# A change to a kernel

A Trainium2 kernel in Tile. Each change is traced through the code before it is run; then its result is given, and at the end why.

## The inputs

From the reference program:

~~~python
D_MODEL = 1024
BATCH = 1
SEQ = 1024
DEPTH = 2
N_A_LAYERS = DEPTH // 2
N_B_LAYERS = DEPTH - N_A_LAYERS
RET_HEADS = 4
RET_QK_DIM = 256
RET_V_DIM = 512
RET_WIDTH = RET_HEADS * RET_V_DIM
RET_QK_WIDTH = RET_HEADS * RET_QK_DIM
RET_CHUNK = 128
ROPE_BASE = 10000.0
SB_HEADS = 8
SB_QK_DIM = 128
SB_V_DIM = 256
SB_QK_WIDTH = SB_HEADS * SB_QK_DIM
SB_WIDTH = SB_HEADS * SB_V_DIM
SB_BLOCK = 128
EPS = 1e-6
kernel_name = "yoco_retention_stickbreaking_hybrid"
_drawn_inputs = setup_inputs
def setup_inputs(seed: int = 0) -> dict:
    key = jax.random.key(seed)
    ks = jax.random.split(key, 12)
    d = D_MODEL
    ret_in_cols = 2 * RET_QK_WIDTH + 2 * RET_WIDTH
    sb_in_cols = SB_QK_WIDTH + SB_WIDTH
    kv_cols = SB_QK_WIDTH + SB_WIDTH
    def gain(k, shape):
        return 1.0 + 0.02 * jax.random.normal(k, shape, jnp.float32)
    def dense(k, shape, fan_in):
        return jax.random.normal(k, shape, jnp.float32) * (fan_in ** -0.5)
    return {
        "x": jax.random.normal(ks[0], (BATCH, SEQ, d), jnp.float32),
        "ret_norm_pre": gain(ks[1], (N_A_LAYERS, d)),
        "ret_w_in": dense(ks[2], (N_A_LAYERS, d, ret_in_cols), d),
        "ret_w_out": dense(ks[3], (N_A_LAYERS, RET_WIDTH, d), RET_WIDTH),
        "ret_norm_post": gain(ks[4], (N_A_LAYERS, d)),
        "kv_norm": gain(ks[5], (d,)),
        "w_kv": dense(ks[6], (d, kv_cols), d),
        "sb_norm_pre": gain(ks[7], (N_B_LAYERS, d)),
        "sb_w_in": dense(ks[8], (N_B_LAYERS, d, sb_in_cols), d),
        "sb_w_out": dense(ks[9], (N_B_LAYERS, SB_WIDTH, d), SB_WIDTH),
        "sb_norm_post": gain(ks[10], (N_B_LAYERS, d)),
    }
def setup_inputs(seed=0):
    import zlib
    import numpy as np
    out = dict(_drawn_inputs(seed))
    spreads = {}
    factors = {'ret_norm_post': 3.309, 'kv_norm': 4.223, 'sb_norm_pre': 4.375, 'sb_norm_post': 5.052}
    for name, (base, spread) in spreads.items():
        noise = np.random.default_rng([zlib.crc32(name.encode()), seed]).standard_normal(out[name].shape)
        drawn = base * np.exp(spread * noise) if base else spread * noise
        out[name] = __import__('jax').numpy.asarray(drawn.astype(out[name].dtype))
    for name, factor in factors.items():
        out[name] = (out[name] * factor).astype(out[name].dtype)
    return out
~~~

## The kernel

This version passes the check below.

~~~python
import math
from contextlib import ExitStack
import numpy as np
import concourse.bass as bass
import concourse.tile as tile
from concourse import mybir
from concourse._compat import with_exitstack
F32 = mybir.dt.float32
F32R = mybir.dt.float32r
AF = mybir.ActivationFunctionType
ALU = mybir.AluOpType
D = 1024
SEQ = 1024
HT = 512
NH = 4
QK = 256
VD = 512
NPAIR = 4
EPS = 1e-6
GAMMA = [math.exp(math.log1p(-(2.0 ** (-5.0 - h)))) for h in range(NH)]
SKEW = 2
LEAD = 2
QSCALE = 1.0 / math.sqrt(128.0)
G_PRE, G_POST, G_KV, G_SB, G_SBPOST = range(5)
@with_exitstack
def trunk(ctx, tc, xT, wts, gains, trig, ident_in, cols, out):
    nc = tc.nc
    sb = ctx.enter_context(tc.tile_pool(name="sb", bufs=1))
    ps = ctx.enter_context(tc.tile_pool(name="ps", bufs=1, space=bass.MemoryType.PSUM))
    dr = ctx.enter_context(tc.tile_pool(name="dr", bufs=1, space=bass.MemoryType.DRAM))
    BUFS = dict(xh=8, tab=2, wraw=6, whl=3, S=2, qk=1, v=4, vo=4, oT=1, A=5, sgn=2, AT=3,
                ko=2, sg=4, f2=6, acc=2, small=24, col=8, sc0=1, sc1=1, sc2=1, sc3=1, ma=2, mb=2, z=2, o=2)
    cnt = [0]
    def S(tag, shape, dt=F32):
        cnt[0] += 1
        return sb.tile([128] + list(shape), dt, tag=tag, name=f"{tag}{cnt[0]}", bufs=BUFS[tag])
    def PS(tag):
        cnt[0] += 1
        return ps.tile([128, 512], F32, tag=tag, name=f"p{tag}{cnt[0]}", bufs=BUFS[tag])
    def DRAM(name, dt):
        return dr.tile([128, 1024], dt, tag=name, name=name)
    def hl(tag):
        return S(tag, [2, 512], F32R)
    def f32(ap):
        return ap.bitcast(F32)
    def dma(dst, src, eng=nc.sync):
        eng.dma_start(dst.bitcast(F32), src.bitcast(F32))
    keep = tc.keep_in_program_order
    V, A_, G, MM = nc.vector, nc.scalar, nc.gpsimd, nc.tensor.matmul
    gn = sb.tile([128, 48], F32, name="gn")
    dma(gn[:, 0:40], gains)
    cc = sb.tile([128, 32], F32, name="cc")
    mhalf = sb.tile([128, 8], F32, name="mhalf")
    V.memset(mhalf[:], -0.5)
    warm = sb.tile([128, 8], F32, name="warm")
    A_.activation(warm[:], mhalf[:], AF.Sigmoid)
    ident = sb.tile([128, 128], F32, name="ident")
    identr = sb.tile([128, 128], F32R, name="identr")
    onesr = sb.tile([128, 128], F32R, name="onesr")
    ones = sb.tile([128, 128], F32, name="ones")
    V.memset(ones[:], 1.0)
    banks4 = ("ma", "ma", "mb", "mb")
    def late_constants():
        dma(ident[:], ident_in)
        dma(cc[:], cols)
        V.tensor_copy(identr[:], ident[:])
        V.tensor_copy(onesr[:], ones[:])
    def gcol(which, c):
        return gn[:, which * 8 + c:which * 8 + c + 1]
    def unit(idx, gain=None):
        w = S("whl", [2, 1024], F32R)
        for c in range(2):
            o = 512 * c
            raw = S("wraw", [512])
            dma(raw[:], wts[idx, :, o:o + 512])
            if c and not gain:
                hi, lo = w[:, 0, o:o + 512], w[:, 1, o:o + 512]
                A_.activation(hi, raw[:], AF.Copy)
                A_.activation(lo, f32(hi), AF.Copy, scale=-1.0)
                G.dma_start(lo, wts[idx, :, o:o + 512], accum_op=ALU.add)
                continue
            for a, b, g in [(p[0] - o, p[1] - o, p[2]) for p in gain if o <= p[0] < o + 512] if gain else [(0, 512, None)]:
                split((w[:, 0, o + a:o + b], w[:, 1, o + a:o + b]), raw[:, a:b], g)
        return w
    def mm3(p, lh, ll, rh, rl, start, stop, goes_on=False):
        kw = dict(skip_group_check=True) if goes_on else {}
        MM(p, lh, rh, start=start, stop=False, **kw)
        MM(p, lh, rl, start=False, stop=False, **kw)
        MM(p, ll, rh, start=False, stop=stop, **kw)
    class Chunks(list):
        def __init__(self, chunks, pre=None):
            super().__init__(chunks)
            self.pre = pre
        def __getitem__(self, i):
            x = super().__getitem__(i)
            return Chunks(x, None if i.start else self.pre) if isinstance(i, slice) else x
        def __add__(self, other):
            turn = self[-2]
            def both():
                other.pre()
                turn()
            return Chunks(list(self)[:-2] + [both, self[-1]] + list(other), self.pre)
    def ahead(n, make):
        box = {}
        def get(u):
            if u < n and u not in box:
                box[u] = make(u)
            return box.get(u)
        return get
    def proj(base, xh, typ, evac, gain=None):
        box = {}
        get = ahead(4, lambda kk: unit(base + kk, gain(kk) if gain else None))
        def chunk(j):
            kk, half, c = j // 4, j // 2 % 2, j % 2
            i = 2 * kk + c
            if j == 0:
                box["b"] = [PS(n) for n in banks4]
            w, x, banks = get(kk), xh[i], box["b"]
            if j % 4 == LEAD:
                get(kk + 1)
            for b in (2 * half, 2 * half + 1):
                bl = slice(128 * b, 128 * b + 128)
                if typ == "N":
                    n = slice(512 * c + 128 * b, 512 * c + 128 * b + 128)
                    mm3(banks[b][:], w[:, 0, n], w[:, 1, n], x[:, 0, :], x[:, 1, :], i == 0, i == 7)
                else:
                    n = slice(512 * c, 512 * c + 512)
                    mm3(banks[b][:], x[:, 0, bl], x[:, 1, bl], w[:, 0, n], w[:, 1, n], i == 0, i == 7)
            if j >= 12 and c:
                evac(2 * half, banks)
        return Chunks([lambda j=j: chunk(j) for j in range(16)], lambda: get(0))
    def outproj(base, oT, y_d, first, acc=None, tags=None):
        box = {}
        get = ahead(4, lambda ng: unit(base + ng))
        def sum_so_far(c):
            y = S("f2", [512])
            if not first:
                dma(y[:], y_d[c])
            return y
        sums = ahead(8, sum_so_far)
        def chunk(j):
            c, half = divmod(j, 2)
            ng, b = divmod(c, 2)
            w = get(ng)
            if j % 4 == LEAD:
                get(ng + 1)
            if half == 0:
                box["p"] = PS(tags[c % 4] if tags and c < 4 else banks4[c % 4])
                sums(c)
                if not first:
                    sums(c + 1)
                    sums(c + 2)
            p, y = box["p"], sums(c)
            for e in (2 * half, 2 * half + 1):
                n = slice(256 * e + 128 * b, 256 * e + 128 * b + 128)
                mm3(p[:], w[:, 0, n], w[:, 1, n], oT()[e][:, 0, :], oT()[e][:, 1, :], e == 0, e == 3)
            if half == 0:
                return
            if first:
                A_.activation(y[:], p[:], AF.Copy)
            else:
                V.tensor_tensor(y[:], p[:], y[:], ALU.add)
            dma(y_d[c], y[:])
            if acc is not None:
                sumsq(acc, y[:], c)
        return Chunks([lambda j=j: chunk(j) for j in range(16)], lambda: get(0))
    def merge(main, *sides, nxt=None):
        done = [0] * len(sides)
        for i, m in enumerate(main):
            if nxt and nxt.pre and i == len(main) - 2:
                nxt.pre()
            m()
            for k, (steps, lead, tail) in enumerate(sides):
                n = len(main) - lead - tail
                upto = min(len(steps), len(steps) * max(0, i + 1 - lead) // n)
                while done[k] < upto:
                    steps[done[k]]()
                    done[k] += 1
    def sumsq(acc, src, c):
        if c == 0:
            acc.append(S("acc", [512]))
            A_.activation(acc[0][:], src, AF.Square)
        else:
            t = S("f2", [512])
            A_.activation(t[:], src, AF.Square)
            G.tensor_tensor(acc[0][:], acc[0][:], t[:], ALU.add)
    def rstd_col(acc):
        p = PS("z")
        for b in range(4):
            MM(p[:, b:b + 1], acc[:, 128 * b:128 * b + 128], ones[:, 0:1], start=True, stop=True)
        ms = S("small", [4])
        V.tensor_scalar(ms[:], p[:, 0:4], 1.0 / D, EPS, ALU.mult, ALU.add)
        col = S("col", [4])
        G.tensor_tensor(col[:], ms[:], mhalf[:, 0:4], ALU.pow)
        return col
    def diag(col):
        d = hl("sgn")
        for b in range(4):
            n = slice(128 * b, 128 * b + 128)
            V.tensor_scalar(d[:, 0, n], ident[:], col[:, b:b + 1], None, ALU.mult)
            V.scalar_tensor_tensor(d[:, 1, n], ident[:], col[:, b:b + 1], f32(d[:, 0, n]), ALU.mult, ALU.subtract)
        return d
    def keep_row(d):
        p = PS("z")
        for l in range(2):
            MM(p[:], onesr[:], d[:, l, :], start=l == 0, stop=l == 1)
        row = S("acc", [512])
        A_.activation(row[:], p[:], AF.Copy)
        return row
    def split(dst, src, scale=None):
        if scale is None:
            A_.activation(dst[0], src, AF.Copy)
            V.tensor_tensor(dst[1], src, f32(dst[0]), ALU.subtract)
        else:
            A_.activation(dst[0], src, AF.Copy, scale=scale)
            V.scalar_tensor_tensor(dst[1], src, scale, f32(dst[0]), ALU.mult, ALU.subtract)
    def flat(x):
        return x[:, :, :].rearrange("p a b -> p (a b)")
    st_d = [[DRAM(f"st{h}{d}", F32R) for d in range(2)] for h in range(NH)]
    y_d = [[dr.tile([128, 512], F32, tag=f"y{t}{c}", name=f"y{t}{c}") for c in range(8)] for t in range(2)]
    h_d = [[DRAM(f"h{t}{c}", F32) for c in range(4)] for t in range(2)]
    k_d = [DRAM(f"k{h}", F32R) for h in range(8)]
    v_d = [[DRAM(f"v{p}{b}", F32R) for b in range(4)] for p in range(NPAIR)]
    class Ctx:
        pass
    xp = xT.rearrange("(c k p) t -> k p c t", c=2, k=4, p=128)
    def a_load(t, i, tag):
        raw = S(tag, [1024])
        dma(raw[:].rearrange("p (c t) -> p c t", c=2), xp[i][:, :, HT * t:HT * t + HT])
        return raw
    def a_prep(t):
        X = Ctx()
        X.xh, X.T, X.raw = [None] * 8, [None] * 4, [None] * 4
        X.cos, X.sin = S("tab", [512]), S("tab", [512])
        def tables():
            dma(X.cos[:], trig[0, :, HT * t:HT * t + HT])
            dma(X.sin[:], trig[1, :, HT * t:HT * t + HT])
        tags = ["A"] * 5 + ["AT"] * 3
        def norm(k):
            i, c = k % 4, k // 4
            if t and c == 0:
                X.raw[i] = a_load(t, i, "S")
                if i == 3:
                    tables()
            src = X.raw[i][:, 512 * c:512 * c + 512]
            V.scalar_tensor_tensor(src, src, gcol(G_PRE, k), X.row[:], ALU.mult, ALU.mult)
            x = X.xh[k] = hl("xh")
            split((x[:, 0, :], x[:, 1, :]), src)
        def sums(i):
            raw = X.raw[i]
            q = [raw[:, 256 * n:256 * n + 256] for n in range(4)]
            X.T[i] = []
            a, b = S("f2", [2, 256]), S("f2", [2, 256])
            V.tensor_tensor(a[:, 0], q[0], q[1], ALU.subtract)
            V.tensor_tensor(a[:, 1], q[2], a[:, 0], ALU.subtract)
            V.tensor_tensor(b[:, 0], q[2], q[0], ALU.subtract)
            V.tensor_tensor(b[:, 1], q[3], a[:, 1], ALU.subtract)
            for f in (a, b):
                x = S(tags.pop(0), [2, 2, 256], F32R)
                split((x[:, :, 0, :], x[:, :, 1, :]), f[:])
                X.T[i] += [x[:, 0], x[:, 1]]
        if t:
            return X, [f for i in range(4) for f in (lambda i=i: norm(i), lambda i=i: norm(4 + i), lambda i=i: sums(i))]
        first = Ctx()
        first.xh = [None] * 8
        def load(k):
            i, c = k % 4, k // 4
            if c == 0:
                X.raw[i] = S("S" if i < 2 else "ko", [1024])
            src = X.raw[i][:, 512 * c:512 * c + 512]
            dma(src, xT[128 * k:128 * k + 128, 0:HT])
            if k == 0:
                first.o = S("oT", [4, 2, 512], F32R)
            if k == 4:
                first.o = S("qk", [4, 2, 512], F32R)
            x = first.xh[k] = first.o[:, k % 4]
            split((x[:, 0, :], x[:, 1, :]), src, gcol(G_PRE, k))
            if k == 0:
                first.acc = S("acc", [512])
                A_.activation(first.acc[:], src, AF.Square)
            else:
                f = S("f2", [512])
                A_.activation(f[:], src, AF.Square)
                V.tensor_tensor(first.acc[:], first.acc[:], f[:], ALU.add)
        def stat1():
            tables()
            first.col = rstd_col(first.acc)
        def stat2():
            first.d = diag(first.col)
        def stat3():
            X.row = keep_row(first.d)
        return X, first, [lambda k=k: load(k) for k in range(8)], \
            [stat1, stat2, stat3] + [lambda k=k: norm(k) for k in range(8)], [lambda i=i: sums(i) for i in range(4)]
    def a_stats(t):
        box = {}
        def sq(i):
            for k in (2 * i - 2, 2 * i - 1):
                if k < 0:
                    continue
                raw = box[k]
                if k == 0:
                    box["acc"] = S("acc", [512])
                    A_.activation(box["acc"][:], raw[:], AF.Square)
                else:
                    A_.activation(raw[:], raw[:], AF.Square)
                    G.tensor_tensor(box["acc"][:], box["acc"][:], raw[:], ALU.add)
            for k in (2 * i, 2 * i + 1):
                if k < 8:
                    raw = box[k] = S("sg", [512])
                    dma(raw[:], xT[128 * k:128 * k + 128, HT * t:HT * t + HT])
        def col():
            box["col"] = rstd_col(box["acc"])
        def dia():
            box["d"] = diag(box["col"])
        def row():
            rowh[0] = keep_row(box["d"])
        return [lambda i=i: sq(i) for i in range(5)] + [col, dia, row]
    def rope(x1, x2, cos, sin, res):
        t1, t2, t3, t4 = [S("f2", [512]) for _ in range(4)]
        V.tensor_tensor(t1[:], x1[:], cos[:], ALU.mult)
        V.tensor_tensor(t3[:], x1[:], sin[:], ALU.mult)
        V.tensor_tensor(t2[:], x2[:], sin[:], ALU.mult)
        V.tensor_tensor(t4[:], x2[:], cos[:], ALU.mult)
        G.tensor_tensor(t1[:], t1[:], t2[:], ALU.subtract)
        G.tensor_tensor(t3[:], t3[:], t4[:], ALU.add)
        for r, tt in zip(res, (t1, t3)):
            split((r[:, 0, :], r[:, 1, :]), tt[:])
    class AHead:
        def __init__(self, t, h, X):
            self.t, self.h, self.X, self.base = t, h, X, 16 * h
        def qk(self):
            def evac(n, bk):
                if n == 0:
                    self.qkt = S("qk", [4, 2, 512], F32R)
                res = [self.qkt[:, n], self.qkt[:, n + 1]]
                rope(bk[n], bk[n + 1], self.X.cos, self.X.sin, res)
                if n:
                    self.k = res
                else:
                    self.q = res
            return proj(self.base, self.X.xh, "N", evac)
        def vput(self, tb, src, c):
            x = self.v[tb] = hl("v")
            split((x[:, 0, :], x[:, 1, :]), src, c)
        def gput(self, tb, src):
            g = self.sg[tb] = S("sg", [512])
            A_.activation(g[:], src, AF.Sigmoid)
            V.tensor_tensor(g[:], src, g[:], ALU.mult)
        def first_v(self, X):
            self.v = [None] * 4
            def evac(n, bv):
                vc = S("small", [4])
                V.tensor_tensor(vc[:], X.col[:], cc[:, 4 * self.h:4 * self.h + 4], ALU.mult)
                for b in (n, n + 1):
                    self.vput(b, bv[b][:], vc[:, b:b + 1])
            return proj(self.base + 4, X.xh, "V", evac)
        def first_g(self):
            self.sg = [None] * 4
            def evac(n, bg):
                for b in (n, n + 1):
                    self.gput(b, bg[b][:])
            return proj(self.base + 8, self.X.xh, "V", evac)
        def vg(self):
            X, base, h = self.X, self.base, self.h
            self.v, self.sg = [None] * 4, [None] * 4
            box = {"S": [None, None]}
            def left(n, i):
                w = S("whl", [2, 1024], F32R)
                if n == 5:
                    box["S"][i] = S("S", [1024])
                for c in range(2):
                    cl = slice(512 * c, 512 * c + 512)
                    def load(which, kk):
                        raw = S("wraw", [512])
                        dma(raw[:], wts[base + 4 + 4 * which + kk, :, cl])
                        return raw[:]
                    s = box["S"][i][:, cl] if box["S"][i] else None
                    if n == 1:
                        src = load(0, i)
                    elif n == 2:
                        src = load(0, 2 + i)
                    elif n == 5:
                        a, b, src = load(1, i), load(1, 2 + i), s
                        V.tensor_tensor(src, a, b, ALU.add)
                    elif n == 6:
                        a, src = load(0, i), s
                        V.tensor_tensor(src, src, a, ALU.subtract)
                    elif n == 3:
                        src = load(0, 2 + i)
                        V.tensor_tensor(src, src, s, ALU.subtract)
                    elif n == 7:
                        a, src = load(1, 2 + i), s
                        V.tensor_tensor(src, a, src, ALU.subtract)
                    else:
                        src = load(1, 2 + i)
                    split((w[:, 0, cl], w[:, 1, cl]), src)
                return w
            def right(n, kt, tb):
                tl = slice(128 * tb, 128 * tb + 128)
                if n in (1, 2, 3):
                    x, o = X.xh[kt + (0 if n == 1 else 4)], 0 if n == 3 else 256
                    return [x[:, l, o + 128 * tb:o + 128 * tb + 128] for l in range(2)]
                return [X.T[kt][{5: 0, 6: 1, 7: 2, 4: 3}[n]][:, l, tl] for l in range(2)]
            def copy(p):
                c = S("f2", [512])
                A_.activation(c[:], p[:], AF.Copy)
                return c
            def plus(c, p):
                V.tensor_tensor(c[:], p[:], c[:], ALU.add)
                return c[:]
            order = [(n, i) for n in (1, 2, 5, 6, 3, 7, 4) for i in range(2)]
            get = ahead(14, lambda at: left(*order[at]))
            def chunk(n, i, kk):
                if kk == 0:
                    at = order.index((n, i))
                    get(at)
                    get(at + 1)
                    box["w"] = get(at)
                    if i == 0:
                        first = {1: "ma", 2: "o", 5: "mb", 4: "mb"}.get(n)
                        if first:
                            box["p", n] = [PS(first), PS(first)]
                w, kt = box["w"], 2 * i + kk
                banks = box["p", {6: 1, 7: 1, 3: 5}.get(n, n)]
                first = n in (1, 2, 5, 4)
                for tb in range(2):
                    xh, xl = right(n, kt, tb)
                    cl = slice(512 * kk, 512 * kk + 512)
                    mm3(banks[tb][:], xh, xl, w[:, 0, cl], w[:, 1, cl], first and kt == 0, kt == 3, goes_on=not first)
                if kt < 3:
                    return
                for tb, p in enumerate(banks):
                    if n in (1, 5, 6, 7):
                        box[n, tb] = copy(p)
                    if n in (1, 5, 6):
                        pass
                    elif n == 2:
                        self.vput(2 + tb, plus(box[1, tb], p), cc[:, 4 * h + 2 + tb:4 * h + 3 + tb])
                    elif n == 3:
                        self.vput(tb, plus(box[6, tb], p), cc[:, 4 * h + tb:4 * h + tb + 1])
                    elif n == 7:
                        self.gput(tb, plus(box[5, tb], p))
                    else:
                        self.gput(2 + tb, plus(box[7, tb], p))
            return Chunks([lambda n=n, i=i, kk=kk: chunk(n, i, kk) for n, i in order for kk in range(2)], lambda: get(0))
        def out(self, y_d, acc=None, tags=None):
            return outproj(self.base + 12, lambda: self.oT, y_d, self.h == 0, acc, tags)
        def scores(self):
            q, k = self.q, self.k
            self.sc, self.kn = [], []
            def kt(tb):
                p = PS("z")
                for l in range(2):
                    for d in range(2):
                        nc.tensor.transpose(p[:, 256 * l + 128 * d:256 * l + 128 * d + 128].bitcast(F32R),
                                            k[d][:, l, 128 * tb:128 * tb + 128], identr[:])
                n = S("vo", [2, 256], F32R)
                A_.activation(n[:].rearrange("p a b -> p (a b)"), p[:], AF.Copy)
                self.kn.append(n)
            def score(jb):
                w = 512 - 128 * jb
                p = PS("z")
                jl = slice(128 * jb, 128 * jb + 128)
                for d in range(2):
                    mm3(p[:, :w], k[d][:, 0, jl], k[d][:, 1, jl], q[d][:, 0, 128 * jb:], q[d][:, 1, 128 * jb:], d == 0, d == 1)
                s = S(f"sc{jb}", [2, w], F32R)
                split((s[:, 0, :w], s[:, 1, :w]), p[:, :w])
                G.affine_select(s[:, :, 0:128], f32(s[:, :, 0:128]), [[0, 2], [1, 128]], ALU.is_ge, 0.0,
                                base=0, channel_multiplier=-1)
                self.sc.append(s)
            st = [lambda jb=jb: score(jb) for jb in range(4)]
            if self.t == 0:
                st += [lambda tb=tb: kt(tb) for tb in range(4)]
            return st
        def mix(self):
            h, q = self.h, self.q
            self.on, self.state = [], []
            def state_out(d):
                p = PS("o")
                for tb in range(4):
                    n, kn, v = slice(128 * d, 128 * d + 128), self.kn[tb], self.v[tb]
                    mm3(p[:], kn[:, 0, n], kn[:, 1, n], v[:, 0, :], v[:, 1, :], tb == 0, tb == 3)
                s = hl("ko")
                gg = GAMMA[h] ** HT
                A_.activation(s[:, 0, :], p[:], AF.Copy, scale=gg)
                V.scalar_tensor_tensor(s[:, 1, :], p[:], gg, f32(s[:, 0, :]), ALU.mult, ALU.subtract)
                dma(st_d[h][d][:], flat(s))
            def state_in():
                for d in range(2):
                    s = hl("ko")
                    dma(flat(s), st_d[h][d][:])
                    self.state.append(s)
            def o(ib):
                p = PS("o")
                il = slice(128 * ib, 128 * ib + 128)
                for d, s in enumerate(self.state):
                    mm3(p[:], q[d][:, 0, il], q[d][:, 1, il], s[:, 0, :], s[:, 1, :], d == 0, False)
                for jb in range(ib + 1):
                    n = slice(128 * (ib - jb), 128 * (ib - jb) + 128)
                    sc, v = self.sc[jb], self.v[jb]
                    mm3(p[:], sc[:, 0, n], sc[:, 1, n], v[:, 0, :], v[:, 1, :], not self.state and jb == 0, jb == ib)
                bs, mv = S("small", [6]), S("small", [2])
                V.bn_stats(bs[:], p[:])
                V.bn_aggr(mv[:], bs[:])
                nm = S("small", [1])
                V.tensor_scalar(nm[:], mv[:, 0:1], -1.0, None, ALU.mult)
                r, nb = S("small", [1]), S("small", [1])
                G.tensor_tensor(r[:], mv[:, 1:2], cc[:, 16 + 4 * h + ib:17 + 4 * h + ib], ALU.add)
                G.tensor_tensor(r[:], r[:], mhalf[:, 0:1], ALU.pow)
                G.tensor_tensor(nb[:], nm[:], r[:], ALU.mult)
                late.append((ib, p, r, nb))
                if ib:
                    normed()
            late = []
            def normed():
                ib, p, r, nb = late.pop(0)
                if ib % 2 == 0:
                    self.on2 = S("sgn", [1024])
                on = self.on2[:, 512 * (ib % 2):512 * (ib % 2) + 512]
                A_.activation(on, p[:], AF.Identity, scale=r[:], bias=nb[:])
                self.on.append(on)
            os = [lambda ib=ib: o(ib) for ib in range(4)] + [normed]
            if self.t == 0:
                self.give = [lambda d=d: state_out(d) for d in range(2)]
                return os
            self.give = []
            return [state_in] + os
        def begin(self):
            steps = self.mix()
            self.left = steps[self.nmix:]
            return steps[:self.nmix]
        def rest(self):
            return self.left if self.nmix else self.mix()
        def tail(self):
            return self.rest() + self.gate(), 1, 4
        def gate(self):
            o = S("qk" if self.h == NH - 1 else "oT", [4, 2, 512], F32R)
            self.oT = [o[:, e] for e in range(4)]
            def step(ib):
                on = self.on[ib]
                V.tensor_tensor(on, on, self.sg[ib][:], ALU.mult)
                pt = PS("z")
                il = slice(128 * ib, 128 * ib + 128)
                for e in range(4):
                    nc.tensor.transpose(pt[:, 128 * e:128 * e + 128], on[:, 128 * e:128 * e + 128], ident[:])
                split((o[:, :, 0, il], o[:, :, 1, il]), pt[:].rearrange("p (e n) -> p e n", e=4))
            return [lambda ib=ib: step(ib) for ib in range(4)]
    def a_post(t, y_d, acc):
        box = {}
        def stat1():
            box["col"] = rstd_col(acc[0])
        def stat2():
            box["d"] = diag(box["col"])
        def row():
            box["rows"] = keep_row(box["d"])
            box["acc"] = S("acc", [512])
        def load(k):
            y, raw = box[k] = pair(k) if t else (S("vo", [512]), S("vo", [512]))
            dma(y[:], y_d[k])
            dma(raw[:], xT[128 * k:128 * k + 128, HT * t:HT * t + HT])
        def add(k):
            c2, c = divmod(k, 2)
            y, raw = box[k]
            V.scalar_tensor_tensor(y[:], y[:], gcol(G_POST, k), box["rows"][:], ALU.mult, ALU.mult)
            (V if t else G).tensor_tensor(y[:], y[:], raw[:], ALU.add)
            dma(h_d[t][c2][:, 512 * c:512 * c + 512], y[:])
        def square(k):
            y, raw = box[k]
            if k == 0:
                A_.activation(box["acc"][:], y[:], AF.Square)
            else:
                A_.activation(raw[:], y[:], AF.Square)
                G.tensor_tensor(box["acc"][:], box["acc"][:], raw[:], ALU.add)
        def stat3():
            colh[t] = rstd_col(box["acc"])
        return [stat1, stat2, row] + in_turn(8, 3 if t else 0, load, add, square) + [stat3]
    def in_turn(n, lead, load, add, square=None):
        def step(k):
            if k == 0:
                for i in range(lead):
                    load(i)
            if k + lead < n:
                load(k + lead)
            add(k)
            if square and k:
                square(k - 1)
            if square and k == n - 1:
                square(k)
        return [lambda k=k: step(k) for k in range(n)]
    def pair(k):
        if k % 3 == 2:
            return S("tab", [512]), S("tab", [512])
        x = S("S", [2, 512])
        return x[:, 0], x[:, 1]
    def c_prep(t):
        X = Ctx()
        X.xh = [None] * 8
        box = {}
        def load(k):
            c2, c = divmod(k, 2)
            if c == 0:
                raw = box["raw"] = S("A", [2, 512])
                dma(flat(raw), h_d[t][c2][:])
                V.tensor_tensor(raw[:], raw[:], rowh[0][:].unsqueeze(1).broadcast_to([128, 2, 512]), ALU.mult)
            x = X.xh[k] = hl("xh")
            split((x[:, 0, :], x[:, 1, :]), box["raw"][:, c])
        return X, [lambda k=k: load(k) for k in range(8)]
    def c_stats(t):
        box = {}
        def dia():
            box["d"] = diag(colh[t])
        def row():
            rowh[0] = keep_row(box["d"])
        return [dia, row]
    def gkq(kk):
        return [(512 * c + 256 * s, 512 * c + 256 * s + 256, gcol((G_KV, G_SB)[s], 2 * kk + c))
                for c in range(2) for s in range(2)]
    def gone(which):
        return lambda kk: [(512 * c, 512 * c + 512, gcol(which, 2 * kk + c)) for c in range(2)]
    class CPair:
        def __init__(self, t, pr, X):
            self.t, self.pr, self.X, self.base, self.off = t, pr, X, 64 + 16 * pr, HT * t
            self.oT = [None] * 4
            self.A = [[], []]
        def kqproj(self):
            self.kq = []
            def evac(n0, bk):
                if n0 == 0:
                    self.kqt = S("qk", [4, 2, 512], F32R)
                for n in (n0, n0 + 1):
                    x = self.kqt[:, n]
                    split((x[:, 0, :], x[:, 1, :]), bk[n][:], None if n < 2 else QSCALE)
                    self.kq.append(x)
                    if n < 2 and self.t == 0:
                        dma(k_d[2 * self.pr + n][:], flat(x))
            return proj(self.base, self.X.xh, "N", evac, gkq)
        def vproj(self):
            self.v = []
            def evac(n, bv):
                for b in (n, n + 1):
                    x = S("v", [2, 2, 256], F32R)
                    pv = bv[b][:].rearrange("p (h e) -> p h e", h=2)
                    split((x[:, :, 0, :], x[:, :, 1, :]), pv)
                    self.v.append(x)
                    if self.t == 0:
                        dma(v_d[self.pr][b][:], x[:].rearrange("p h l e -> p (h l e)"))
            return proj(self.base + 4, self.X.xh, "V", evac, gone(G_KV))
        def gproj(self):
            self.sg = []
            def evac(n, bg):
                for b in (n, n + 1):
                    g = S("sg", [512])
                    A_.activation(g[:], bg[b][:], AF.Sigmoid)
                    V.tensor_tensor(g[:], bg[b][:], g[:], ALU.mult)
                    self.sg.append(g)
            return proj(self.base + 8, self.X.xh, "N", evac, gone(G_SB))
        def out(self, y_d, acc=None):
            return outproj(self.base + 12, lambda: self.oT, y_d, self.pr == 0, acc)
        def rows(self, hh):
            box = {}
            def row(tb, part):
                K, Q, off = self.kq[hh], self.kq[2 + hh], self.off
                if self.t and tb == 0 and part == 0:
                    box["Ko"] = hl("ko")
                    dma(flat(box["Ko"]), k_d[2 * self.pr + hh][:])
                w = 128 * tb + 128
                W = off + w
                if part == 0:
                    box["a"], box["n"] = S("A", [1024]), S("sgn", [1024])
                a, n = box["a"], box["n"]
                ql = slice(128 * tb, 128 * tb + 128)
                o, KK, ww = (0, box["Ko"], 512) if self.t and part == 0 else (off, K, w)
                p = PS("z")
                mm3(p[:, :ww], Q[:, 0, ql], Q[:, 1, ql], KK[:, 0, :ww], KK[:, 1, :ww], True, True)
                A_.activation(n[:, o:o + ww], p[:, :ww], AF.Sigmoid, scale=-1.0)
                A_.activation(a[:, o:o + ww], p[:, :ww], AF.Sigmoid)
                if part == self.t:
                    dg = slice(W - 128, W)
                    G.affine_select(n[:, dg], n[:, dg], [[-1, 128]], ALU.is_gt, 1.0, base=0, channel_multiplier=1)
                    G.affine_select(a[:, dg], a[:, dg], [[-1, 128]], ALU.is_gt, 0.0, base=0, channel_multiplier=1)
                    V.tensor_tensor_scan(n[:, :W][:, ::-1], n[:, :W][:, ::-1], n[:, :W][:, ::-1], 1.0, ALU.mult, ALU.bypass)
                    V.tensor_tensor(a[:, :W - 1], a[:, :W - 1], n[:, 1:W], ALU.mult)
                    self.A[hh].append(a)
            return [lambda tb=tb, part=part: row(tb, part) for tb in range(4) for part in range(self.t + 1)]
        def tail(self):
            self.gate0()
            st, gate = self.mix(1)
            return st + [gate], 3, 1
        def mix(self, hh):
            blocks = ([(0, s) for s in range(4)] if self.t else []) + [(1, s) for s in range(4)]
            nb = len(blocks)
            at, vv = [None] * nb, [None] * nb
            box = {}
            def turn(i):
                own, s = blocks[i]
                t0 = s if own else 0
                c0 = (self.off if own else 0) + 128 * s
                if not own:
                    vo = S("vo", [2, 256], F32R)
                    dma(flat(vo), v_d[self.pr][s][:, 512 * hh:512 * hh + 512])
                    vv[i] = (vo[:, 0, :], vo[:, 1, :])
                else:
                    vv[i] = (self.v[s][:, hh, 0, :], self.v[s][:, hh, 1, :])
                p = PS("z")
                for tb in range(t0, 4):
                    nc.tensor.transpose(p[:, 128 * tb:128 * tb + 128], self.A[hh][tb][:, c0:c0 + 128], ident[:])
                at[i] = hl("AT")
                tl = slice(128 * t0, 512)
                split((at[i][:, 0, tl], at[i][:, 1, tl]), p[:, tl])
            def mul(i):
                own, s = blocks[i]
                tl = slice(128 * s if own else 0, 512)
                if i == 0:
                    box["po"] = [PS("o"), PS("o")]
                vh, vl = vv[i]
                for e in range(2):
                    el = slice(128 * e, 128 * e + 128)
                    mm3(box["po"][e][:, tl], vh[:, el], vl[:, el], at[i][:, 0, tl], at[i][:, 1, tl], i == 0, i == nb - 1)
            def step(i):
                if i < nb:
                    turn(i)
                if i >= SKEW:
                    mul(i - SKEW)
            def gate():
                for e in range(2):
                    j = 2 * hh + e
                    V.tensor_tensor(self.sg[j][:], box["po"][e][:], self.sg[j][:], ALU.mult)
                    if j == 0:
                        self.o = S("qk" if self.pr == NPAIR - 1 else "oT", [4, 2, 512], F32R)
                    x = self.oT[j] = self.o[:, j]
                    split((x[:, 0, :], x[:, 1, :]), self.sg[j][:])
            return [lambda i=i: step(i) for i in range(nb + SKEW)], gate
    def c_post(t, y_d, acc):
        box = {}
        def stat1():
            box["col"] = rstd_col(acc[0])
        def stat2():
            box["d"] = diag(box["col"])
        def row():
            box["rows"] = keep_row(box["d"])
        def load(k):
            c2, c = divmod(k, 2)
            y, raw = box[k] = pair(k)
            dma(y[:], y_d[k])
            dma(raw[:], h_d[t][c2][:, 512 * c:512 * c + 512])
        def add(k):
            y, raw = box[k]
            V.scalar_tensor_tensor(y[:], y[:], gcol(G_SBPOST, k), box["rows"][:], ALU.mult, ALU.mult)
            V.tensor_tensor(y[:], y[:], raw[:], ALU.add)
            dma(out[128 * k:128 * k + 128, HT * t:HT * t + HT], y[:])
        return [stat1, stat2, row] + in_turn(8, 2, load, add)
    def finish(t, P, y_d):
        w = [[None, None] for _ in range(4)]
        hs, y, acc, box = [], [], S("acc", [512]), {}
        def prep(ng):
            for i in range(2):
                raw = S("wraw", [512])
                dma(raw[:], wts[P.base + 12 + ng, :, 512 * i:512 * i + 512])
                x = w[ng][i] = hl("xh")
                split((x[:, 0, :], x[:, 1, :]), raw[:])
            a = S("A", [1024])
            dma(a[:], h_d[t][ng][:])
            hs.append(a)
        def fetch():
            f = S("oT", [8, 512])
            for c in range(8):
                dma(f[:, c], y_d[c])
                y.append(f[:, c])
        def chunk(th, c):
            ng, b = divmod(c, 2)
            tl = slice(256 * th, 256 * th + 256)
            p = PS(banks4[c % 4])
            for e in range(4):
                n = slice(256 * (e % 2) + 128 * b, 256 * (e % 2) + 128 * b + 128)
                x, o = w[ng][e // 2], P.oT[e]
                mm3(p[:, :256], x[:, 0, n], x[:, 1, n], o[:, 0, tl], o[:, 1, tl], e == 0, e == 3)
            V.tensor_tensor(y[c][:, tl], p[:, :256], y[c][:, tl], ALU.add)
            if c == 0:
                A_.activation(acc[:, tl], y[c][:, tl], AF.Square)
            else:
                q = S("f2", [512])
                A_.activation(q[:, :256], y[c][:, tl], AF.Square)
                (V if th else G).tensor_tensor(acc[:, tl], acc[:, tl], q[:, :256], ALU.add)
        def col(th):
            p = PS("z")
            for b in range(2):
                o = 256 * th + 128 * b
                MM(p[:, b:b + 1], acc[:, o:o + 128], ones[:, 0:1], start=True, stop=True)
            ms, r, d = S("small", [2]), S("col", [4]), S("f2", [512])
            V.tensor_scalar(ms[:], p[:, 0:2], 1.0 / D, EPS, ALU.mult, ALU.add)
            G.tensor_tensor(r[:, 0:2], ms[:], mhalf[:, 0:2], ALU.pow)
            for b in range(2):
                V.tensor_scalar(d[:, 128 * b:128 * b + 128], ident[:], r[:, b:b + 1], None, ALU.mult)
            box["d"] = d
        def row(th):
            box["row"] = PS("z")
            MM(box["row"][:, :256], ones[:], box["d"][:, :256], start=True, stop=True)
        def write(th, k):
            tl = slice(256 * th, 256 * th + 256)
            h = hs[k // 2][:, 512 * (k % 2) + 256 * th:512 * (k % 2) + 256 * th + 256]
            V.scalar_tensor_tensor(y[k][:, tl], y[k][:, tl], gcol(G_SBPOST, k), box["row"][:, :256], ALU.mult, ALU.mult)
            (G if th == 0 or k in (0, 2, 4) else V).tensor_tensor(y[k][:, tl], y[k][:, tl], h, ALU.add)
            dma(out[128 * k:128 * k + 128, HT * t + 256 * th:HT * t + 256 * th + 256], y[k][:, tl])
        def post(th):
            return [lambda: col(th), lambda: row(th)] + [lambda k=k: write(th, k) for k in range(8)]
        return [lambda ng=ng: prep(ng) for ng in range(4)], fetch, \
            [[lambda c=c, th=th: chunk(th, c) for c in range(8)] for th in range(2)], post
    colh, rowh = [None, None], [None]
    def run():
        phases = [("A", 0), ("A", 1), ("C", 0), ("C", 1)]
        X, first, load, norm, sums = a_prep(0)
        post, pend = [], []
        def go(main, sides=None):
            if pend:
                m, s = pend.pop()
                merge(m, *(s() if s else []), nxt=main)
            if main is not None:
                pend.append((main, sides))
        for ip, (kind, t) in enumerate(phases):
            yd, last = y_d[ip % 2], None
            nxt = phases[ip + 1] if ip + 1 < len(phases) else None
            n0, n1, n2 = 4, 5, 2
            post3 = [post[:n0], post[n0:n0 + n1], post[n0 + n1:n0 + n1 + n2], post[n0 + n1 + n2:]]
            pre = []
            if nxt:
                pre = a_stats(nxt[1]) if nxt[0] == "A" else c_stats(nxt[1])
            for u in range(4):
                if kind == "A":
                    H = AHead(t, u, X)
                    if u == 0 and ip == 0:
                        main = H.first_v(first)
                        load[0]()
                        for k in range(8):
                            main[2 * k]()
                            if k == 0:
                                late_constants()
                            for n in load[3 * k + 1:3 * k + 4]:
                                n()
                            main[2 * k + 1]()
                            if k > 2:
                                norm[k - 3]()
                        go(H.qk(), lambda: [(norm[5:], 0, 4)])
                        go(H.first_g(), lambda H=H: [(H.scores(), 6, 0), (sums, 0, 6)])
                        H.nmix = 0
                        last = H
                        continue
                    elif u == 0:
                        go(H.qk())
                    else:
                        n = 7 if ip == 0 and u == 1 else 8
                        go(H.qk(), lambda L=last, n=n: [(L.rest(), 0, n), (L.gate(), 18 - n, 2)])
                        held = last.out(yd, None, None if u < 3 else ("ma",) * 4)
                        go(held if u < 3 else held[:4],
                           lambda H=H, L=last, u=u, side=(pre if u == 2 and nxt[0] == "A" else post[:5] if u == 1 else post[7:10] if u == 2 else pre, 0, 2 if u < 3 else 0):
                           [(L.give, 0, 12 if u < 3 else 0), side, (H.scores(), 5, 1) if u < 3 else ([], 0, 0)])
                        held = held[4:]
                    H.nmix = 3 if t else 2
                    go(H.vg(), lambda H=H, u=u, more=post[5:7] if u == 1 else post[10:] if u == 2 else []:
                       [([], 0, 0) if 0 < u < 3 else (H.scores(), 3, 15), (H.begin(), 20, 0), (more, 4, 8)])
                    last = H
                else:
                    P = CPair(t, u, X)
                    if u == 0:
                        go(P.kqproj())
                        go(P.vproj(), lambda P=P: [(P.rows(0), 2, 0), (post3[0], 5, 0)])
                    else:
                        def ends(L=last, more=post3[2] if u == 1 else []):
                            L.gate0()
                            st, gate = L.mix(1)
                            return [(st + [gate], 6, 2), (more, 0, 4)]
                        go(P.kqproj(), ends)
                        held = last.out(yd)
                        if u < 3:
                            go(held + P.vproj(), lambda P=P, more=(post3[3], 4, 0) if u == 1 else (pre, 8, 8): [(P.rows(0), 4, 8), more])
                        else:
                            go(P.vproj(), lambda P=P: [(P.rows(0), 4, 4)])
                    def weigh(P=P, u=u):
                        st, gate = P.mix(0)
                        P.gate0 = gate
                        return [(st + P.rows(1), 5 if u == 0 else 0, 0), (post3[1] if u == 0 else [], 2, 0)]
                    go(P.gproj(), weigh)
                    last = P
            acc = []
            if nxt:
                go(held, lambda L=last: [L.tail(), (load[:n], 0, 0)])
                X, load = (a_prep if nxt[0] == "A" else c_prep)(nxt[1])
                X.row = rowh[0]
                n = len(load) // 2
                go(last.out(yd, acc), lambda L=last, load=load, n=n: [(L.give if kind == "A" else [], 0, 12), (load[n:], 0, 4)])
                post = (a_post if kind == "A" else c_post)(t, yd, acc)
            else:
                go(None)
                prep, fetch, (first, second), post = finish(t, last, yd)
                merge(held, last.tail(), (prep, 0, 0))
                fetch()
                merge(first)
                merge(second, (post(0), 1, 1))
                for s in post(1):
                    s()
    run()
def _shape_constants():
    half = QK // 2
    inv = (np.float32(1.0) / (np.float32(10000.0) ** (np.arange(half, dtype=np.float32) / np.float32(half)))).astype(np.float32)
    ang = (np.arange(SEQ, dtype=np.float32)[None, :] * inv[:, None]).astype(np.float32)
    trig = np.stack([np.cos(ang.astype(np.float64)), np.sin(ang.astype(np.float64))]).astype(np.float32)
    cols = np.zeros((128, 32), np.float64)
    p = np.arange(128, dtype=np.float64)
    for h in range(NH):
        for b in range(4):
            lg = math.log1p(-(2.0 ** (-5.0 - h)))
            t = 128 * b + p
            cols[:, 4 * h + b] = np.exp(-lg * t)
            cols[:, 16 + 4 * h + b] = EPS * 256.0 * np.exp(-2.0 * lg * t)
    return trig, np.eye(128, dtype=np.float32), cols.astype(np.float32)
def _in_units(w):
    return w.reshape(4, 2, 128, 512).transpose(0, 2, 1, 3).reshape(4, 128, 1024)
def _out_units(w):
    return w.reshape(4, 128, 4, 256).transpose(2, 1, 0, 3).reshape(4, 128, 1024)
def kernel(x, ret_norm_pre, ret_w_in, ret_w_out, ret_norm_post, kv_norm, w_kv,
           sb_norm_pre, sb_w_in, sb_w_out, sb_norm_post):
    import concourse.bacc as bacc
    from concourse.bass_utils import run_bass_kernel_spmd
    x = np.asarray(x)
    wi, wo = np.asarray(ret_w_in)[0], np.asarray(ret_w_out)[0]
    wk, si, so = np.asarray(w_kv), np.asarray(sb_w_in)[0], np.asarray(sb_w_out)[0]
    units = []
    for h in range(NH):
        a, b = 256 * h, 512 * h
        units += [_in_units(np.concatenate([wi[:, a:a + 256], wi[:, 1024 + a:1280 + a]], axis=1)),
                  _in_units(wi[:, 2048 + b:2560 + b]), _in_units(wi[:, 4096 + b:4608 + b]),
                  _out_units(wo[b:b + 512])]
    for p in range(NPAIR):
        a, b = 256 * p, 512 * p
        units += [_in_units(np.concatenate([wk[:, a:a + 256], si[:, a:a + 256]], axis=1)),
                  _in_units(wk[:, 1024 + b:1536 + b]), _in_units(si[:, 1024 + b:1536 + b]),
                  _out_units(so[b:b + 512])]
    gains = np.stack([np.asarray(g).reshape(8, 128) for g in
                      (ret_norm_pre, ret_norm_post, kv_norm, sb_norm_pre, sb_norm_post)])
    trig, ident, cols = _shape_constants()
    ins = {
        "xT": np.ascontiguousarray(x[0].T),
        "wts": np.ascontiguousarray(np.concatenate(units)),
        "gains": np.ascontiguousarray(gains.transpose(2, 0, 1).reshape(128, 40)),
        "trig": trig,
        "ident": ident,
        "cols": cols,
    }
    nc = bacc.Bacc("TRN2", target_bir_lowering=False, num_devices=1, dynamic_dma_scratch_size=1024)
    arrays, args = {}, []
    for name, a in ins.items():
        arrays[f"in_{name}_dram"] = a
        args.append(nc.dram_tensor(f"in_{name}_dram", a.shape, mybir.dt.from_np(a.dtype), kind="ExternalInput").ap())
    args.append(nc.dram_tensor("out_0_dram", (D, SEQ), F32, kind="ExternalOutput").ap())
    with tile.TileContext(nc) as tc:
        trunk(tc, *args)
    r = run_bass_kernel_spmd(nc, [arrays], core_ids=[0])
    return np.ascontiguousarray(r.results[0]["out_0_dram"].T)[None]
~~~

## The check

Each version is built for the chip and then run in the instruction-level simulator with its race detector on. The run must end, and the outputs must be finite and agree with the reference within bounds. A version can fail by a data race, a semaphore race, a deadlock, NaN or inf, wrong values, a read of memory that it has not written, or a refusal by the build. The simulator fills memory that was never written with NaN and refuses most reads of bytes that still belong to an earlier tile. Tile gives a tile its slot at its first write; tiles of one tag take their slots in the order in which the code first writes them, while other ready work may be reordered; a deadlock over slots is found when the kernel is built.

## Change 1, to the kernel above

~~~diff
--- before.py
+++ after.py
@@ -73,12 +73,6 @@
             o = 512 * c
             raw = S("wraw", [512])
             dma(raw[:], wts[idx, :, o:o + 512])
-            if c and not gain:
-                hi, lo = w[:, 0, o:o + 512], w[:, 1, o:o + 512]
-                A_.activation(hi, raw[:], AF.Copy)
-                A_.activation(lo, f32(hi), AF.Copy, scale=-1.0)
-                G.dma_start(lo, wts[idx, :, o:o + 512], accum_op=ALU.add)
-                continue
             for a, b, g in [(p[0] - o, p[1] - o, p[2]) for p in gain if o <= p[0] < o + 512] if gain else [(0, 512, None)]:
                 split((w[:, 0, o + a:o + b], w[:, 1, o + a:o + b]), raw[:, a:b], g)
         return w
@@ -897,7 +891,8 @@
                 merge(second, (post(0), 1, 1))
                 for s in post(1):
                     s()
-    run()
+    with tc.manual_schedule():
+        run()
 def _shape_constants():
     half = QK // 2
     inv = (np.float32(1.0) / (np.float32(10000.0) ** (np.arange(half, dtype=np.float32) / np.float32(half)))).astype(np.float32)
~~~

### Trace

1. Hunk 1 deletes the branch of `unit` for `c and not gain`: an ACT copy to `hi`, an ACT negated copy to `lo`, and the accumulating `G.dma_start(lo, ...)`. The second half now goes through `split`. Tags `whl` (3 slots) and `wraw` (6) are touched, with shapes unchanged. Hunk 2 wraps `run()` in `tc.manual_schedule()`. It changes no tile, shape, bank or index, only who decides the instruction order.

2. Does the deleted branch leave bytes of `w` unwritten? With `gain` None the list is `[(0, 512, None)]`, for c=0 and c=1 alike. For c=1, o=512, so `split` writes `w[:, 0, 512:1024]` and `w[:, 1, 512:1024]`. ACT writes the high part and VectorE writes `src - hi` as the low part. The arithmetic equals the old `-hi + w`. VectorE reads two SBUF tensors that both start at partition 0, which is legal. This closes, and the semaphore traffic of the removed DMA goes with it.

3. `split` is defined after `unit` in `trunk`. Is it bound when called? `unit` is first called inside `run()`, after every definition. Closed.

4. Hunk 2: what must hold if instructions stay in the order the code writes them? The body of `manual_schedule` is not printed; its name and the scope around all of `run()` say that the written order is the order of each engine. A tile's first write then needs a free slot, and the accesses that free it must not stand behind that write on the same queue. `dma` defaults to `nc.sync`, so loads and stores share one queue. Each tag with lookahead therefore has to be counted in written order.

5. `whl`, 3 slots: `proj` holds kk and kk+1. `nxt.pre` runs two chunks before the end, when only kk=3 is live, so 2 are held. In `vg`, `get(at)` and `get(at + 1)` hold 2, and at chunk 26 the next main's unit joins the last one. Fits.

6. PSUM: `mix` in an AHead holds p of ib and of ib-1 in `o`, 2 slots, and `normed` frees the older before the next `PS("o")`. In `vg`, n=2's `o` pair is read at chunk 7 and `begin` starts at chunk 20. The second `mb` pair (n=4) comes after n=3 is read. Fits.

7. `f2`, 6 slots: `outproj` holds y of c, c+1 and c+2, plus one square; `sums` in `a_prep(1)` adds a and b. That is six at most from the free pool. `qk`, 1 slot: `L.rest()` has tail 8 or 7, so it ends by chunk 8, before the next head's `evac(0)` at chunk 13. `kn` in `vo`: `give` ends by chunk 3 and `scores` starts at lead 5. All fit.

8. `a_post(0)`: lead 0, `vo` pairs. Step k loads pair k, adds it, then squares k-1, so two pairs (4 tiles) are live in 4 slots. Fits.

9. `a_post(1)`: `in_turn(8, 3 if t else 0, load, add, square)` has lead 3. Step 0 runs `load(0)`, `load(1)`, `load(2)`, then `load(k + lead)` = `load(3)`, and only then `add(0)`. By `pair`, k=0 and k=1 take one `S` tile each, k=2 takes two `tab` tiles, and k=3 takes a third `S` tile. `S=2`. Where is the release of the first `S` tile?

10. Pair 0's y and raw are the two halves of that one `S` tile. Its last accessors are `add(0)`'s VectorE ops, `dma(h_d[t][c2][...], y[:])`, and `square(0)`, which runs in step 1. The first write of the third `S` tile is `dma(y[:], y_d[3])` on the sync queue. The store of y0 is on the same queue, written later. So load 3 waits for the store of y0, and the store stands behind load 3: a cycle. It does not depend on data or timing.

11. Could a free scheduler pass it? Yes: the store of y0 is a different instruction and may be placed before load 3, which explains why the version without hunk 2 works. In written order nothing may.

12. `c_post`: lead 2. Step 0 loads 0, 1, then 2 (`tab`); step 1 loads 3 (`S`) after `add(0)` and its store. Fits, so lead 3 is the exception. `tab` repeats the fault in `a_post(1)`: step 2 runs `load(5)` before `add(2)`.

13. Finding: hunk 1 is sound. Hunk 2 fixes an order in which `a_post(1)` needs three `S` tiles from two slots, with the freeing store queued behind the waiting load. Phase C, t=0 reaches it on every run. The forecast is a slot deadlock, found when the kernel is built; the remaining doubt is how strictly the unprinted scope keeps the written order.

Verdict before the run: it deadlocks (chance of passing: 13 in 100).

### Result

The version deadlocked.

~~~text
DeadlockException: Deadlock detected!
Tile S1565_8373 (needed by I-8374, InstDMACopy from kernel.py::47) is waiting for a slot of tag 'S' of pool 'sb' (bufs=2); all of that tag's slots are held by S1561_8363, S1562_8366.
If the tiles on a line above must be live at the same time, raise bufs= for their tag or give some of them another tag.
  line 949, in kernel: with tile.TileContext(nc) as tc:
~~~

## Trying a fix

Steps 9 and 10 found it: `S1561` and `S1562` are pairs 0 and 1 of `a_post(1)`, names 1563 and 1564 go to the `tab` pair, and `S1565` is `load(3)`, whose DMA I-8374 finds both slots held. In `finish`, `prep(1)` asks for a sixth `A` tile one chunk before `turn(4)` frees one.

~~~diff
--- before.py
+++ after.py
@@ -568,5 +568,5 @@
         def stat3():
             colh[t] = rstd_col(box["acc"])
-        return [stat1, stat2, row] + in_turn(8, 3 if t else 0, load, add, square) + [stat3]
+        return [stat1, stat2, row] + in_turn(8, 1 if t else 0, load, add, square) + [stat3]
     def in_turn(n, lead, load, add, square=None):
         def step(k):
@@ -886,5 +886,5 @@
                 go(None)
                 prep, fetch, (first, second), post = finish(t, last, yd)
-                merge(held, last.tail(), (prep, 0, 0))
+                merge(held, last.tail(), (prep, 1, 0))
                 fetch()
                 merge(first)
~~~

With lead 1, `load(3)` is written in step 2, after the store of pair 0 and `square(0)` of step 1; every later `S` and `tab` load likewise follows the last use of the pair it replaces. With lead 1 for `prep`, its second `A` tile comes at chunk 8, after `turn(4)`. No tile is added. The residual risk is an unseen slot cycle later in phase C that the first stop hid, or a race that the written order exposes. Chance of passing: 82 in 100.

The patched version passed the check.

The run confirms that with lead 1 in `a_post(1)` and lead 1 for `prep` the build orders every instruction and the check passes; the patched version was not run on a chip. The patch cures the fault, with all of `run()` still under `manual_schedule`. It gives up loads written up to three pairs ahead. No run tested the `prep` hunk alone, so it is not proven that `A` needed it: the release there waits on TensorE transposes, not on a later store.

## Why change 1 failed

A tile gets its slot at its first write, by the check's stated rule. In written order, no access that frees that slot may stand behind the waiting write on the same queue, or wait for something that does. Before the change, free scheduling protected these lines, since the store of pair 0 could be placed ahead of the load of pair 3. The body of `manual_schedule` is not printed.

On a chip. The build stops while the instructions are being ordered, so no program exists and nothing reaches a chip.

The trace in hindsight. Steps 9 and 10 decided it, and for the right cause. Step 12 rightly cleared `c_post` with lead 2.

Step 6 is false where it says "`begin` starts at chunk 20": 20 is only the lead of a 28-chunk main. By `merge`'s integer division the first step follows chunk 23 with two steps, or chunk 22 with three. The bank conclusion stands.

Step 5 undercounts `whl` for u=3. There `held[:4]` runs as a main of its own: at its chunk 2 unit 0 is live, `nxt.pre` adds the first unit of `vg`, and `get(ng + 1)` adds unit 1 of the output projection. That unit stays held through `vg` beside `get(at)` and `get(at + 1)`, so three tiles are live and not two. With three slots it still fits.

Steps 4 and 11 rested on a reading of the unprinted scope. The deadlock with lead 3, and the pass of the patched version under the same scope, support that reading. The `tab` fault named in step 12 is gone too: with lead 1, `load(5)` is written in step 4, after `add(2)` and `square(2)`. Step 7 and the other slot counts did not cover `prep` in `finish`, where a sixth `A` tile is written while five are held.

To carry over. When a change fixes the written order of the queues, count for each tag with a prefetch lead how many tiles are first written before the first release, and check whether any access that must end before the slot is free stands later on the queue of the waiting load, or waits for something that does. Here that access was a store.
